# A change to a kernel

A Trainium2 kernel in Tile. Each change is traced through the code before it is run; then its result is given, and at the end why.

## The inputs

From the reference program:

~~~python
D_MODEL = 1024
BATCH = 1
SEQ = 256
DEPTH = 2
N_A_LAYERS = DEPTH // 2
N_B_LAYERS = DEPTH - N_A_LAYERS
HEAD_DIM = 64
A_HEADS = D_MODEL // (2 * HEAD_DIM)
A_VDIM = 2 * HEAD_DIM
A_QK_WIDTH = A_HEADS * 2 * HEAD_DIM
A_V_WIDTH = A_HEADS * A_VDIM
B_HEADS = D_MODEL // HEAD_DIM
B_WIDTH = B_HEADS * HEAD_DIM
FFN_HIDDEN = 256 * ((8 * D_MODEL // 3 + 255) // 256)
BLOCK_Q = 128
NUM_BUCKETS = 32
MAX_DISTANCE = 128
N_MOD = 9
EPS = 1e-6
DEPTH_2 = 1
N_MEM = 256
SC_WIDTH = D_MODEL
SC_KERNEL = 3
CF_WIDTH = D_MODEL
CF_KERNEL = 31
XA_HEADS = 4
XA_HEAD_DIM = D_MODEL // XA_HEADS
PEER_HEADS = 8
PEER_NKEYS = 128
PEER_TOPK = 16
PEER_QDIM = 256
PEER_HALF = PEER_QDIM // 2
PEER_EXPERTS = PEER_NKEYS * PEER_NKEYS
PEER_CHUNK = 128
IN_COLS = 3 * SC_WIDTH + 2 * CF_WIDTH + 2 * D_MODEL
_drawn_inputs = setup_inputs
def setup_inputs(seed=0):
    out = dict(first_inputs(seed))
    for name, value in second_inputs(seed + 1).items():
        if name != "x":
            out[name + "_2"] = value
    return out
def setup_inputs(seed=0):
    import zlib
    import numpy as np
    out = dict(_drawn_inputs(seed))
    spreads = {}
    factors = {'norm_g': 3.036,
     'a_lambda': 4.542,
     'a_subln_g': 3.97,
     'kv_ada_b': 3.365,
     'kv_norm_g': 4.913,
     'cf_b_pw1_2': 4.069,
     'cf_conv_b_2': 2.688,
     'cf_ln_g_2': 3.91,
     'cf_ln_b_2': 4.441,
     'cf_b_pw2_2': 3.095,
     'norm_xa_g_2': 8.0,
     'norm_mem_g_2': 7.204,
     'final_norm_g_2': 8.036,
     'norm_peer_g_2': 8.0,
     'peer_u_2': 2.673}
    for name, (base, spread) in spreads.items():
        noise = np.random.default_rng([zlib.crc32(name.encode()), seed]).standard_normal(out[name].shape)
        drawn = base * np.exp(spread * noise) if base else spread * noise
        out[name] = __import__('jax').numpy.asarray(drawn.astype(out[name].dtype))
    for name, factor in factors.items():
        out[name] = (out[name] * factor).astype(out[name].dtype)
    return out
~~~

## The kernel

This version passes the check below. Parts that the changes do not touch are left out, as marked.

~~~python
import math
from contextlib import ExitStack, nullcontext
import numpy as np
import concourse.bass as bass
import concourse.tile as tile
from concourse import mybir
from concourse._compat import with_exitstack
F32 = mybir.dt.float32
F32R = mybir.dt.float32r
BF16 = mybir.dt.bfloat16
U32 = mybir.dt.uint32
AF = mybir.ActivationFunctionType
ALU = mybir.AluOpType
PSUM = bass.MemoryType.PSUM
D = 1024
T = 256
KT = 8
FH = 2816
FKT = FH // 128
TE = T + 2
EPS = 1e-6
BIG = 1e30
NEG = -3.0e38
NB = 32
LAM0 = 0.8 - 0.6 * math.exp(-0.3 * 0)
VEC = {}
_n = 0
for _name, _cnt in (
    ("norm_g", 48), ("ada_b", 144), ("kv_ada_b", 16), ("kv_norm_g", 8), ("final_g", 8),
    ("norm_mix_g_2", 8), ("cf_b_pw1_2", 16), ("sc_conv_w_2", 24), ("cf_conv_w_2", 248),
    ("cf_conv_b_2", 8), ("cf_ln_g_2", 8), ("cf_ln_b_2", 8), ("cf_b_pw2_2", 8),
    ("norm_xa_g_2", 8), ("norm_mem_g_2", 8), ("norm_peer_g_2", 8), ("a_subln_g", 1),
):
    VEC[_name] = (_n, _cnt)
    _n += _cnt
NVEC = _n
def t5_bucket(rel):
    n = np.maximum(rel, 0)
    me = NB // 2
    nf = np.maximum(n, 1).astype(np.float32)
    large = me + (np.log(nf / me) / math.log(128 / me) * (NB - me)).astype(np.int32)
    return np.where(n < me, n, np.minimum(large, NB - 1))
@with_exitstack
def forward(ctx: ExitStack, tc: tile.TileContext, io, out, tap=None):
    nc = tc.nc
    pe, act, dve, pool, sync = nc.tensor, nc.scalar, nc.vector, nc.gpsimd, nc.sync
    const = ctx.enter_context(tc.tile_pool(name="const", bufs=1))
    xp = ctx.enter_context(tc.tile_pool(name="xp", bufs=1))
    hp = ctx.enter_context(tc.tile_pool(name="hp", bufs=1))
    ps = ctx.enter_context(tc.tile_pool(name="ps", bufs=4, space=PSUM))
    wkp = [None]
    BANKS = {"mm": 3, "lg": 2, "pt": 1, "po": 2}
    def bank(tag, shape):
        return ps.tile(shape, F32, tag=tag, name=tag, bufs=BANKS[tag])
    def mm_bank(shape):
        return bank("mm", shape)
    def work(tag, shape, dt=F32, bufs=2, pool_=None):
        return (pool_ or wkp[0]).tile(shape, dt, tag=tag, name=tag, bufs=bufs)
    cst = const.tile([128, 4, 128], F32, name="cst")
    vec = const.tile([128, NVEC], F32, name="vec")
    xT = xp.tile([128, KT, T], F32, name="xT")
    ones0 = const.tile([128, 256], F32, name="ones0")
    ones = ones0[:, 0:128]
    eps_c = const.tile([128, 1], F32, name="eps_c")
    dve.memset(ones0, 0.0)
    dve.memset(ones, 1.0)
    dve.memset(eps_c, EPS)
    ident, flip, tri, iota = (cst[:, i, :] for i in range(4))
    def v(name, i=0, n=1):
        c = VEC[name][0] + i
        return vec[:, c:c + n]
    class Weights:
        def __init__(self, pool_, raw_bufs, bufs):
            self.p, self.rb, self.b = pool_, raw_bufs, bufs
            self.raw = None
        def pieces(self, src, n=2048, whole=(), loads=1):
            raw = self.p.tile([128, 2048], F32, tag="raw", name="raw", bufs=self.rb)
            for i in range(loads):
                c = slice(i * n // loads, (i + 1) * n // loads)
                last_load[0] = sync.dma_start(out=raw[:, c], in_=src[:, c])
            o = 0
            while o < n:
                m = min(1024, n - o)
                yield (raw[:, o:o + m],) if o // 1024 in whole else self.split(raw[:, o:o + m], m)
                o += m
        def split(self, r, m):
            hi = self.p.tile([128, 1024], F32R, tag="whi", name="whi", bufs=self.b)
            lo = self.p.tile([128, 1024], F32R, tag="wlo", name="wlo", bufs=self.b)
            act.activation(hi[:, :m], r, AF.Copy)
            last_split[0] = dve.tensor_tensor(lo[:, :m], r, hi[:, :m], op=ALU.subtract)
            return hi, lo
    background = []
    last_load = [None]
    last_split = [None]
    paced = [False]
    rate = [1.0, 0.0]
    def after(ref):
        return tc.issue_after(ref[0].ins) if ref[0] is not None else nullcontext()
    def step(n=1):
        for _ in range(n):
            while background:
                try:
                    with after(last_split) if paced[0] else nullcontext():
                        next(background[0])
                    break
                except StopIteration:
                    background.pop(0)
    def tick():
        rate[1] += rate[0]
        while rate[1] >= 1.0:
            rate[1] -= 1.0
            step()
    def mm3(o, a, b, start, stop):
        pe.matmul(o, a[0], b[0], start=start, stop=False)
        pe.matmul(o, a[0], b[1], start=False, stop=False)
        pe.matmul(o, a[1], b[0], start=False, stop=stop)
    def tok(h, k, a=0, b=T):
        return h[0][:, k, a:b], h[1][:, k, a:b]
    def blk(piece, k, n=128):
        return piece[0][:, k * n:(k + 1) * n], piece[1][:, k * n:(k + 1) * n]
    def split_into(pair_hi, pair_lo, src, func=AF.Copy, **kw):
        act.activation(pair_hi, src, func, **kw)
        dve.tensor_tensor(pair_lo, src, pair_hi, op=ALU.subtract)
    class Stat:
        def __init__(self, on_pe=False):
            self.ps = bank("po", [128, 2, 128])
            self.acc = None
            self.k = 0
            self.on_pe = on_pe
        def sum(self, sq, first, last_):
            for t in range(2):
                o, b = (self.ps, ones0) if first and t == 0 else (self.ps[:, t, :], ones)
                pe.matmul(o, sq[:, t * 128:(t + 1) * 128], b, start=first and t == 0,
                          stop=last_ and t == 1, skip_group_check=True)
        def add(self, ap, scale=1.0):
            sq = work("sq", [128, T], bufs=3)
            act.activation(sq, ap, AF.Square, scale=scale)
            self.k += 1
            if self.on_pe:
                self.sum(sq, self.k == 1, self.k == KT)
            elif self.k == KT:
                self.sum(self.acc, True, False)
                self.sum(sq, False, True)
            elif self.acc is None:
                self.acc = sq
            else:
                acc = work("sqa", [128, T], bufs=3)
                pool.tensor_tensor(acc, self.acc, sq, op=ALU.add)
                self.acc = acc
        def rstd(self):
            r = work("rstd", [128, 2], bufs=3)
            act.activation(r, self.ps[:, :, 0], AF.Sqrt, scale=1.0 / D, bias=eps_c)
            dve.reciprocal(r, r)
            return r
        def rstd_after(self, r1):
            r = work("rstd", [128, 2], bufs=3)
            dve.tensor_tensor(r, r1, r1, op=ALU.mult)
            dve.tensor_tensor(r, self.ps[:, :, 0], r, op=ALU.mult)
            act.activation(r, r, AF.Sqrt, scale=1.0 / D, bias=eps_c)
            dve.reciprocal(r, r)
            return r
    def along_row(r):
        o = bank("pt", [128, T])
        for t in range(2):
            pe.matmul(o[:, t * 128:(t + 1) * 128], r[:, t:t + 1].to_broadcast([128, 128]), ident,
                      start=True, stop=True)
        return o
    def h_tiles():
        return (hp.tile([128, KT, TE], F32R, tag="hhi", name="hi"), hp.tile([128, KT, TE], F32R, tag="hlo", name="lo"))
    class Norm:
        def __init__(self, a, b=None, h=None):
            self.a, self.b = a, b
            self.h = h_tiles() if h is None else h
            if b is not None and h is None:
                hi, lo = (t[:, :, T:TE] for t in self.h)
                bb = b.unsqueeze(2).to_broadcast([128, KT, 2])
                act.activation(hi, bb, AF.Copy)
                dve.tensor_tensor(lo, bb, hi, op=ALU.subtract)
        def add(self, k):
            hi, lo = tok(self.h, k)
            act.activation(hi, xT[:, k, :], AF.Copy, scale=self.a[:, k:k + 1])
            dve.scalar_tensor_tensor(lo, xT[:, k, :], self.a[:, k:k + 1], hi, op0=ALU.mult, op1=ALU.subtract)
        def scaled_by(self, st, r=None, scale=1.0):
            self.row = along_row(st.rstd() if r is None else r)
            self.row_s = const.tile([128, T], F32, tag="row", name="row", bufs=1)
            act.activation(self.row_s, self.row, AF.Copy, scale=scale)
            return self
        def pair(self, p0, p1, keep=None):
            n = T if self.b is None else TE
            o = [bank(t, [128, n]) for t in ("mm", "lg")]
            for k in range(KT):
                for oo, pp in zip(o, (p0, p1)):
                    mm3(oo, blk(pp, k), tok(self.h, k, 0, n), k == 0, k == KT - 1)
            self.scale(keep)
            res = []
# ... lines 196 to 204 left out
        def scale(self, keep=None, r=None):
            row = self.row if r is None else along_row(r)
            for k in range(KT):
                hi, lo = tok(self.h, k)
                t = work("nt", [128, T], bufs=3) if keep is None else keep[:, k, :]
                dve.scalar_tensor_tensor(t, xT[:, k, :], self.a[:, k:k + 1], row, op0=ALU.mult, op1=ALU.mult)
                if self.b is None:
                    split_into(hi, lo, t)
                else:
                    act.activation(hi, t, AF.Identity, bias=self.b[:, k:k + 1])
                    dve.scalar_tensor_tensor(lo, t, self.b[:, k:k + 1], hi, op0=ALU.add, op1=ALU.subtract)
    def fm_pair(p0, p1, h):
        o = [mm_bank([128, T]), mm_bank([128, T])]
        for k in range(KT):
            for oo, pp in zip(o, (p0, p1)):
                mm3(oo, blk(pp, k), tok(h, k), k == 0, k == KT - 1)
        return o
    def fm_one(p, h, h32=None, n=T):
        o = mm_bank([128, n])
        for k in range(KT):
            if len(p) == 1:
                pe.matmul(o, p[0][:, k * 128:(k + 1) * 128], h32[:, k, :], start=(k == 0), stop=(k == KT - 1))
                continue
            mm3(o, blk(p, k), tok(h, k, 0, n), k == 0, k == KT - 1)
        return o
    def proj_fm(W, name, h, consume, c0=0, c1=None, whole=(), h32=None, ahead=None, norm=None, wide=False):
        src = io[name]
        for c in range(c0, src.shape[0] if c1 is None else c1):
            late = (norm is not None) + (norm is not None or wide) if c == c0 else norm is not None and c == c0 + 1
            it = iter(ahead) if ahead and c == c0 else W.pieces(src[c], whole=() if late else whole)
            if norm is not None and c == c0:
                o = norm.pair(next(it), next(it), keep=h32)
            elif late:
                o = fm_pair(next(it), next(it), h)
            else:
                o = (fm_one(p, h, h32) for p in it)
            for i, oo in enumerate(o):
                consume(2 * c + i, oo)
            tick()
    def proj_tm(W, src, h, dst, scale=None):
        o = [mm_bank([128, T]), mm_bank([128, T])]
        it = W.pieces(src)
        for half in range(2):
            p = next(it)
            for kk in range(4):
                k = half * 4 + kk
                for t in range(2):
                    mm3(o[t], tok(h, k, t * 128, t * 128 + 128),
                        blk(p, kk, 256), k == 0, k == KT - 1)
        for t in range(2):
            act.activation(dst[:, t, :], o[t], AF.Copy, scale=1.0 if scale is None else scale[:, t:t + 1])
        tick()
    wsk = ExitStack()
    wp = wsk.enter_context(tc.tile_pool(name="wp", bufs=1))
    wkp[0] = wsk.enter_context(tc.tile_pool(name="wk", bufs=1))
    W = Weights(wp, 3, 4)
    xkv = wsk.enter_context(tc.tile_pool(name="xkv", bufs=1))
    xa_k = xkv.tile([128, KT, T], F32, name="xa_k")
    xa_v = xkv.tile([128, 2, D], F32, name="xa_v")
    first = ExitStack()
    adap = first.enter_context(tc.tile_pool(name="adap", bufs=1))
    msk = ExitStack()
    memp = msk.enter_context(tc.tile_pool(name="memp", bufs=1))
    act.preload_act_table(AF.Sqrt)
    memT = memp.tile([128, KT, T], F32, name="memT")
    for k in (0, 4):
        sync.dma_start(out=memT[:, k:k + 4, :], in_=io["memT"][:, k:k + 4, :])
        if k == 0:
            sync.dma_start(out=vec, in_=io["vec"])
    mods = {}
    def ada_part(src, chunk0, bias, name):
        acc = const.tile([128, KT], F32, name=f"acc_{name}")
        for c in range(4):
            raw = adap.tile([128, 2, D], F32, tag="araw", name="araw", bufs=2)
            with after(last_load):
                sync.dma_start(out=raw, in_=src[chunk0 + c])
            for i in range(2):
                with after(last_split):
                    dve.tensor_tensor_reduce(
                        out=raw[:, i, :], in0=raw[:, i, :], in1=cb, scale=1.0, scalar=0.0,
                        op0=ALU.mult, op1=ALU.add, accum_out=acc[:, 2 * c + i:2 * c + i + 1])
            if c < 3:
                yield
        m = const.tile([128, KT], F32, name=f"mod_{name}")
        dve.tensor_tensor(m, acc, bias, op=ALU.add)
        kind = name[-3:-1]
        if kind == "sc":
            g = v("kv_norm_g", 0, 8) if name[0] == "k" else v(
                "norm_g", (int(name[0]) * 3 + int(name[-1]) - 1) * 8, 8)
            dve.scalar_tensor_tensor(m, m, 1.0, g, op0=ALU.add, op1=ALU.mult)
        elif kind == "gt" and name[-1] != "2":
            dve.tensor_scalar(m, m, 0.5, None, op0=ALU.mult)
        mods[name] = m
        yield
    def ada_all():
        parts = [f"{k}{n}" for n in (1, 2, 3) for k in ("sh", "sc", "gt")]
        for layer in range(2):
            if layer == 1:
                for i, nm in enumerate(("k_sh1", "k_sc1")):
                    yield from ada_part(io["kv_ada"], 4 * i, v("kv_ada_b", 8 * i, 8), nm)
            for i, nm in enumerate(parts):
                yield from ada_part(io[f"ada{layer}"], 4 * i, v("ada_b", 72 * layer + 8 * i, 8),
                                    f"{layer}_{nm}")
    ada = ada_all()
    background.append(ada)
    def mod(name):
        while name not in mods:
            next(ada)
        return mods[name]
    gm_ = v("norm_mem_g_2", 0, 8)
    hm = [memp.tile([128, KT, T], F32R, name=n) for n in ("mhi", "mlo")]
    st = Stat(on_pe=True)
    for k in range(KT):
        st.add(memT[:, k, :])
        hi, lo = tok(hm, k)
        act.activation(hi, memT[:, k, :], AF.Copy, scale=gm_[:, k:k + 1])
        dve.scalar_tensor_tensor(lo, memT[:, k, :], gm_[:, k:k + 1], hi, op0=ALU.mult, op1=ALU.subtract)
    ahead = list(W.pieces(io["w_xk"][0], loads=2))
    sync.dma_start(out=cst, in_=io["cst"])
    cb = adap.tile([128, D], F32, name="cb")
    sync.dma_start(out=cb, in_=bass.AP(tensor=io["c"].tensor, offset=io["c"].offset, ap=[[0, 128], [1, D]]))
    rm = st.rstd()
    act.activation(cb, cb, AF.Silu)
    rm_row = memp.tile([128, T], F32, name="rm_row")
    act.activation(rm_row, along_row(rm), AF.Copy)
    def xa_k_evac(n, o):
        dve.tensor_tensor(xa_k[:, n, :], o, rm_row, op=ALU.mult)
    proj_fm(W, "w_xk", hm, xa_k_evac, wide=True, ahead=ahead)
    sync.dma_start(out=xT, in_=io["xT"])
    for c in range(4):
        proj_tm(W, io["w_xv"][c], hm, xa_v[:, :, c * 256:(c + 1) * 256], scale=rm)
    msk.close()
    rate[0] = 0.6
    st = Stat(on_pe=True)
    for k in range(KT):
        st.add(xT[:, k, :])
    def residual(n, o, s, st, norm):
        dve.scalar_tensor_tensor(xT[:, n, :], o, s, xT[:, n, :], op0=ALU.mult, op1=ALU.add)
        st.add(xT[:, n, :])
        norm.add(n)
    def ffn(f, norm, gate, following, more=None, done=False):
        with tc.tile_pool(name="ff", bufs=1) as fp:
            ghi = fp.tile([128, FKT, T], F32R, name="ghi")
            glo = fp.tile([128, FKT, T], F32R, name="glo")
            src = io[f"ffn_in{f}"]
            h = norm.h
            for j in range(FKT):
                if f == 0 and j in (4, 6, 8, 10, 12, 14):
                    next(beside)
                it = W.pieces(src[j])
                if j == 0 and not done:
                    og, ou = norm.pair(next(it), next(it))
                elif j < 2:
                    og, ou = fm_pair(next(it), next(it), h)
                else:
                    og = fm_one(next(it), h)
                    ou = fm_one(next(it), h)
                sg = work("sil", [128, T], bufs=2)
                act.activation(sg, og, AF.Silu)
                pr = work("pr", [128, T], bufs=2)
                dve.tensor_tensor(pr, sg, ou, op=ALU.mult)
                split_into(ghi[:, j, :], glo[:, j, :], pr)
                tick()
            tc.keep_in_program_order(act.preload_act_table(AF.Sqrt))
            s = mod(gate)
            st = Stat()
            nxt = following()
            src = io[f"ffn_out{f}"]
            def stream():
                for c in range(src.shape[0]):
                    for p in W.pieces(src[c]):
                        for k in range(8):
                            yield blk(p, k)
                    tick()
            wb = stream()
            for n in range(KT):
                o = mm_bank([128, T])
                for k in range(FKT):
                    mm3(o, next(wb), (ghi[:, k, :], glo[:, k, :]), k == 0, k == FKT - 1)
                residual(n, o, s[:, n:n + 1], st, nxt)
                if more is not None:
                    more.add(xT[:, n, :], scale=v("final_g", n))
        return st, nxt
    def norm_of(sc, sh):
        return Norm(mod(sc), mod(sh))
    ask = ExitStack()
    tbp = ask.enter_context(tc.tile_pool(name="tb", bufs=1))
    dram = ask.enter_context(tc.tile_pool(name="dr", bufs=1, space=bass.MemoryType.DRAM))
    TB = tbp.tile([128, 8, 256], F32, name="TB")
    nlam = tbp.tile([128, 1], F32, name="nlam")
    g08 = tbp.tile([128, 1], F32, name="g08")
    qz = [tbp.tile([128, 2, 256], F32, name=f"qz{i}") for i in range(4)]
    for t in qz:
        pool.memset(t[64:128, 0, :], 0.0)
        pool.memset(t[0:64, 1, :], 0.0)
    def prepare_bias():
        oh = tbp.tile([32, 384], F32, name="oh")
        rb = tbp.tile([32, 8], F32, name="rb")
        lamb = tbp.tile([128, 4, 64], F32, name="lamb")
        la = io["a_lambda"]
        pool.dma_start(out=oh, in_=io["t5"])
        pool.dma_start(out=rb, in_=io["rel_bias"])
        pool.dma_start(out=lamb, in_=bass.AP(tensor=la.tensor, offset=la.offset, ap=[[0, 128], [64, 4], [1, 64]]))
        mrow = tbp.tile([8, 384], F32, name="mrow")
        pool.memset(mrow[:, 0:256], 0.0)
        pool.memset(mrow[:, 256:384], BIG)
        yield
        pf = bank("lg", [8, 384])
        pe.matmul(pf, rb, oh, start=True, stop=True)
        dve.scalar_tensor_tensor(mrow, pf, -1.0, mrow, op0=ALU.mult, op1=ALU.add)
        line = dram.tile([8, 384], F32, name="line")
        pool.dma_start(out=line, in_=mrow)
        for q in range(4):
            yield
            rows = dram.tile([2, 128, 384], F32, name=f"rows{q}")
            pool.dma_start(out=rows, in_=line[2 * q:2 * q + 2, :].unsqueeze(1).to_broadcast([2, 128, 384]))
            pool.dma_start(out=TB[:, 2 * q:2 * q + 2, :],
                           in_=bass.AP(tensor=rows.tensor, offset=rows.offset + 127,
                                       ap=[[383, 128], [128 * 384, 2], [1, 256]]))
        yield
        lj = tbp.tile([128, 64], F32, name="lj")
        ls = tbp.tile([128, 2], F32, name="ls")
# ... lines 427 to 429 left out
        dve.tensor_scalar(g08, v("a_subln_g"), 1.0 - LAM0, None, op0=ALU.mult)
        yield
        act.activation(ls, ls, AF.Exp)
        dve.tensor_tensor(nlam, ls[:, 1:2], ls[:, 0:1], op=ALU.subtract)
        dve.tensor_scalar(nlam, nlam, -LAM0, None, op0=ALU.add)
        yield
    norm = norm_of("0_sc1", "0_sh1")
    norm.scale(r=st.rstd())
    beside = prepare_bias()
    next(beside)
    st, norm = ffn(0, norm, "0_gt1", lambda: norm_of("0_sc2", "0_sh2"), done=True)
    if tap:
        tap("x_ffn0", xT)
    next(beside)
    rate[0] = 0.4
    with tc.tile_pool(name="aa", bufs=1) as ap_:
        h = norm.scaled_by(st).h
        V = ap_.tile([128, 2, D], F32, name="V")
        ohi = ap_.tile([128, 8, 256], F32R, name="ohi")
        olo = ap_.tile([128, 8, 256], F32R, name="olo")
        qk = {}
        def a_q(n, o):
            t = qz[n % 4]
            for m in range(2):
                rows = slice(m * 64, m * 64 + 64)
                act.activation(t[rows, m, :], o[rows, :], AF.Copy, scale=-0.125)
            qk["q", n] = t
        def a_k(n, o):
            t = ap_.tile([128, 256], F32, tag="kT", name="kT", bufs=4)
            act.activation(t, o, AF.Copy)
            qk["k", n] = t
        def a_head(hd, ss):
            qT, kT = qk.pop(("q", hd)), qk.pop(("k", hd))
            e = ap_.tile([128, 2, 384], F32, tag="e", name="e", bufs=2)
            nmx = ap_.tile([128, 4], F32, tag="nmx", name="nmx", bufs=2)
            s = ap_.tile([128, 4], F32, tag="sm", name="sm", bufs=2)
            for m in range(2):
                lg = bank("lg", [128, 384])
                pe.matmul(lg[:, 0:128], qT[:, m, 0:128], kT[:, 0:128], start=True, stop=True)
                pe.matmul(lg[:, 128:384], qT[:, m, 128:256], kT, start=True, stop=True)
                for t, (a, b) in enumerate(((0, 128), (128, 384))):
                    c = 2 * m + t
                    dve.tensor_tensor_reduce(
# ... lines 473 to 478 left out
            rs = ap_.tile([128, 4], F32, tag="rs", name="rs", bufs=2)
            dve.reciprocal(rs, s)
            dve.tensor_scalar(rs[:, 2:4], rs[:, 2:4], nlam, None, op0=ALU.mult)
            w = ap_.tile([128, 384], F32, tag="w", name="w", bufs=2)
            for t, (a, b) in enumerate(((0, 128), (128, 384))):
                dve.tensor_scalar(e[:, 1, a:b], e[:, 1, a:b], rs[:, 2 + t:3 + t], None, op0=ALU.mult)
                dve.scalar_tensor_tensor(w[:, a:b], e[:, 0, a:b], rs[:, t:t + 1], e[:, 1, a:b],
# ... lines 486 to 489 left out
            wT = ap_.tile([128, 384], F32, tag="wT", name="wT", bufs=2)
            act.activation(wT, pt, AF.Copy)
            po = bank("po", [128, 2, 128])
            cols = slice(hd * 128, hd * 128 + 128)
            pe.matmul(po[:, 0, :], wT[:, 0:128], V[:, 0, cols], start=True, stop=True)
            pe.matmul(po[:, 1, :], wT[:, 128:256], V[:, 0, cols], start=True, stop=False)
            pe.matmul(po[:, 1, :], wT[:, 256:384], V[:, 1, cols], start=False, stop=True)
            o = ap_.tile([128, 2, 128], F32, tag="on", name="on", bufs=4)
            act.activation(o, po, AF.Copy)
            for t in range(2):
                jk = work("sq", [128, T], bufs=3)
                act.activation(jk[:, :128], o[:, t, :], AF.Square, accum_out=ss[:, (hd % 2) * 2 + t:(hd % 2) * 2 + t + 1])
            return o
        def a_out(hd, o, rr):
            for t in range(2):
                c = (hd % 2) * 2 + t
                dve.tensor_scalar(o[:, t, :], o[:, t, :], rr[:, c:c + 1], None, op0=ALU.mult)
            pt = bank("po", [128, 256])
            for t in range(2):
                pe.transpose(pt[:, t * 128:(t + 1) * 128], o[:, t, :], ident)
            act.activation(ohi[:, hd, :], pt, AF.Copy, scale=g08)
            dve.scalar_tensor_tensor(olo[:, hd, :], pt, g08, ohi[:, hd, :], op0=ALU.mult, op1=ALU.subtract)
        def a_v(c):
            proj_tm(W, io["a_v"][c], h, V[:, :, c * 256:(c + 1) * 256])
        late = []
        for g in range(4):
            proj_fm(W, "a_q", h, a_q, g, g + 1, norm=norm if g == 0 else None)
            proj_fm(W, "a_k", h, a_k, g, g + 1, wide=(g == 0))
            if g == 0:
                a_v(0)
            if g < 3:
                a_v(g + 1)
            ss = ap_.tile([128, 4], F32, tag="ss", name="ss", bufs=2)
# ... lines 523 to 527 left out
            rr = ap_.tile([128, 4], F32, tag="rr", name="rr", bufs=2)
# ... lines 529 to 533 left out
        s = mod("0_gt2")
        st = Stat()
        norm = norm_of("0_sc3", "0_sh3")
        proj_fm(W, "a_w_o", (ohi, olo), lambda n, o: residual(n, o, s[:, n:n + 1], st, norm))
    ask.close()
    if tap:
        tap("x_attn0", xT)
    rate[0] = 0.56
    st, norm = ffn(1, norm.scaled_by(st), "0_gt3", lambda: norm_of("k_sc1", "k_sh1"))
    rate[0] = 0.4
    if tap:
        tap("x_l0", xT)
    bsk = ExitStack()
    bp = bsk.enter_context(tc.tile_pool(name="bp", bufs=1))
    kA = bp.tile([128, 16, T], F32, name="kA")
    vB = bp.tile([128, 2, D], F32, name="vB")
    FN = bp.tile([16, T], F32, name="FN")
    pool.memset(kA[64:128], 0.0)
    pool.memset(kA[64:66], 1.0)
    r = st.rstd()
    with tc.tile_pool(name="kvp", bufs=1) as kp:
        hk = norm.scaled_by(st, r).h
        fg = kp.tile([128, KT, 16], F32, name="fg")
        fgh = kp.tile([128, KT, 16], F32R, name="fgh")
        fgl = kp.tile([128, KT, 16], F32R, name="fgl")
        fb = kp.tile([16, 1], F32, name="fb")
        sync.dma_start(out=fg, in_=io["fgate_w"])
        sync.dma_start(out=fb, in_=io["fgate_b"])
        split_into(fgh, fgl, fg)
        def k_evac(n, o):
            for i in range(2):
                act.activation(kA[0:64, 2 * n + i, :], o[64 * i:64 * i + 64, :], AF.Copy)
        proj_fm(W, "kv_k", hk, k_evac, norm=norm)
        z = mm_bank([16, T])
        for k in range(KT):
            mm3(z, (fgh[:, k, :], fgl[:, k, :]), tok(hk, k), k == 0, k == KT - 1)
        zb = kp.tile([16, T], F32, name="zb")
        dve.tensor_scalar(zb, z, fb, None, op0=ALU.add)
        az = kp.tile([16, T], F32, name="az")
        act.activation(az, zb, AF.Abs)
        act.activation(az, az, AF.Exp, scale=-1.0)
        act.activation(az, az, AF.Ln, bias=1.0)
        dve.scalar_tensor_tensor(zb, zb, 0.0, az, op0=ALU.min, op1=ALU.subtract)
        lft = kp.tile([128, 2, 16], F32, name="lft")
        pl = bank("lg", [128, 2, 16])
# ... lines 579 to 581 left out
        pc = bank("lg", [16, T])
        pe.matmul(pc[:, 0:128], lft[:, 0, :], tri, start=True, stop=True)
        pe.matmul(pc[:, 128:256], lft[:, 0, :], ones, start=True, stop=False)
        pe.matmul(pc[:, 128:256], lft[:, 1, :], tri, start=False, stop=True)
        FT = kp.tile([16, T], F32, name="FT")
        dve.tensor_copy(FT, pc)
        dve.tensor_scalar(FN, pc, -1.0, None, op0=ALU.mult)
        sync.dma_start(out=kA[64:65, :, :], in_=FT)
        for c in range(4):
            proj_tm(W, io["kv_v"][c], hk, vB[:, :, c * 256:(c + 1) * 256])
    norm = Norm(mod("1_sc1"), mod("1_sh1"), h=norm.h)
    norm.scale(r=r)
    rate[0] = 0.6
    st, norm = ffn(2, norm, "1_gt1", lambda: norm_of("1_sc2", "1_sh2"), done=True)
    rate[0] = 0.4
    if tap:
        tap("x_ffn2", xT)
        tap("FN", FN)
    with tc.tile_pool(name="ba", bufs=1) as ap_:
        h = norm.scaled_by(st).h
        ohi = ap_.tile([128, KT, 256], F32R, name="bohi")
        olo = ap_.tile([128, KT, 256], F32R, name="bolo")
        mask = ap_.tile([128, 256], F32, name="mask")
        pool.memset(mask[:, 0:128], 0.0)
        dve.tensor_tensor(mask[:, 128:256], tri, ident, op=ALU.subtract)
        dve.tensor_scalar(mask[:, 128:256], mask[:, 128:256], BIG, None, op0=ALU.mult)
        qA = ap_.tile([128, 16, T], F32, name="qA")
        pool.memset(qA[64:128], 0.0)
        pool.memset(qA[64:66], 1.0)
        sync.dma_start(out=qA[65:66, :, :], in_=FN)
        def b_q(n, o):
            for i in range(2):
                act.activation(qA[0:64, 2 * n + i, :], o[64 * i:64 * i + 64, :], AF.Copy, scale=-0.125)
        def b_pair(n):
            po = bank("po", [128, 2, 2, 128])
            o = ap_.tile([128, 2, 128], F32, tag="on", name="on", bufs=2)
            cols = slice(n * 128, n * 128 + 128)
            for i in range(2):
                hd = 2 * n + i
                lg = bank("lg", [128, 384])
                pe.matmul(lg[:, 0:128], qA[:, hd, 0:128], kA[:, hd, 0:128], start=True, stop=True)
                pe.matmul(lg[:, 128:384], qA[:, hd, 128:256], kA[:, hd, :], start=True, stop=True)
                e = ap_.tile([128, 384], F32, tag="e", name="e", bufs=3)
                nmx = ap_.tile([128, 2], F32, tag="nmx", name="nmx", bufs=3)
                s_ = ap_.tile([128, 2], F32, tag="sm", name="sm", bufs=3)
                for t, (a, b) in enumerate(((0, 128), (128, 384))):
                    dve.tensor_tensor_reduce(
                        out=e[:, a:b], in0=lg[:, a:b], in1=mask[:, 128 - a if t == 0 else 0:256], scale=1.0, scalar=BIG,
# ... lines 630 to 636 left out
                wT = ap_.tile([128, 384], F32, tag="wT", name="wT", bufs=2)
                act.activation(wT, pt, AF.Copy)
                pe.matmul(po[:, i, 0, :], wT[:, 0:128], vB[:, 0, cols], start=True, stop=True)
                pe.matmul(po[:, i, 1, :], wT[:, 128:256], vB[:, 0, cols], start=True, stop=False)
                pe.matmul(po[:, i, 1, :], wT[:, 256:384], vB[:, 1, cols], start=False, stop=True)
                d = slice(i * 64, i * 64 + 64)
                for t in range(2):
                    dve.tensor_scalar(o[:, t, d], po[:, i, t, d], s_[:, t:t + 1], None, op0=ALU.mult)
            pt = bank("po", [128, 256])
            for t in range(2):
                pe.transpose(pt[:, t * 128:(t + 1) * 128], o[:, t, :], ident)
            act.activation(ohi[:, n, :], pt, AF.Copy)
            dve.tensor_tensor(olo[:, n, :], pt, ohi[:, n, :], op=ALU.subtract)
        for g in range(4):
            proj_fm(W, "b_w_q", h, b_q, g, g + 1, norm=norm if g == 0 else None, wide=(g == 1))
            b_pair(2 * g)
            b_pair(2 * g + 1)
        tc.keep_in_program_order(act.preload_act_table(AF.Sqrt))
        s = mod("1_gt2")
        st = Stat()
        norm = norm_of("1_sc3", "1_sh3")
        proj_fm(W, "b_w_o", (ohi, olo), lambda n, o: residual(n, o, s[:, n:n + 1], st, norm))
    bsk.close()
    if tap:
        tap("x_attn1", xT)
    gfm = const.tile([128, KT], F32, name="gfm")
    dve.tensor_tensor(gfm, v("final_g", 0, 8), v("norm_mix_g_2", 0, 8), op=ALU.mult)
    rate[0] = 0.2
    norm.scaled_by(st)
    st2 = Stat()
    st, norm = ffn(3, norm, "1_gt3", lambda: Norm(gfm), more=st2)
    rate[0] = 1.0
    first.close()
    background.clear()
# ... lines 671 to 673 left out
    def residual2(n, o, st, norm):
        dve.tensor_tensor(xT[:, n, :], o, xT[:, n, :], op=ALU.add)
        st.add(xT[:, n, :])
        norm.add(n)
    with tc.tile_pool(name="cv", bufs=1) as cp:
        h32 = cp.tile([128, KT, T], F32, name="h32")
        h = norm.scaled_by(st, r12).h
        cf = cp.tile([128, KT, 288], F32, name="cf")
        cfc = cp.tile([128, KT, T], F32, name="cfc")
        scx = cp.tile([128, KT, 258], F32, name="scx")
        gsc = cp.tile([128, KT, T], F32, name="gsc")
        gcf = cp.tile([128, KT, T], F32, name="gcf")
        pool.memset(cf[:, :, 0:30], 0.0)
        pool.memset(scx[:, :, 0:2], 0.0)
        ready = [0]
        def conv_cf():
            for i0 in range(0, KT, 2):
                while i0 + 1 >= ready[0]:
                    yield
                for j in range(31):
                    for i in (i0, i0 + 1):
                        w, o = v("cf_conv_w_2", i * 31 + j), cfc[:, i, :]
                        if j == 0:
                            dve.tensor_scalar(o, cf[:, i, 0:T], w, v("cf_conv_b_2", i), op0=ALU.mult, op1=ALU.add)
                            continue
                        dve.scalar_tensor_tensor(o, cf[:, i, j:j + T], w, o, op0=ALU.mult, op1=ALU.add)
                        yield
        held = {}
        def cf_evac(n, o):
            i = n // 2
            if n % 2 == 0:
                held["a"] = o
                return
            sg = work("sil", [128, T], bufs=2)
            act.activation(sg, o, AF.Sigmoid, bias=v("cf_b_pw1_2", 8 + i))
            dve.scalar_tensor_tensor(cf[:, i, 30:30 + T], held["a"], v("cf_b_pw1_2", i), sg,
                                     op0=ALU.add, op1=ALU.mult)
            ready[0] = i + 1
            step(4)
        def scx_evac(n, o):
            i = n // 2
            if n % 2 == 0:
                t = work("pr", [128, T], bufs=2)
                act.activation(t, o, AF.Copy)
                held["c"] = t
                return
            dve.tensor_tensor(scx[:, i, 2:2 + T], held["c"], o, op=ALU.mult)
            step(6)
        yhi = cp.tile([128, KT, T], F32R, tag="phi", name="yhi", bufs=2)
        ylo = cp.tile([128, KT, T], F32R, tag="plo", name="ylo", bufs=2)
        def scb_evac(i, o):
            t = cp.tile([128, T], F32, tag="sct", name="sct", bufs=2)
            act.activation(t, scx[:, i, 0:T], AF.Copy, scale=v("sc_conv_w_2", i * 3))
            for j in (1, 2):
                dve.scalar_tensor_tensor(t, scx[:, i, j:j + T], v("sc_conv_w_2", i * 3 + j), t,
                                         op0=ALU.mult, op1=ALU.add)
            dve.tensor_tensor(t, t, o, op=ALU.mult)
            split_into(yhi[:, i, :], ylo[:, i, :], t)
            step(4)
        def gate_evac(n, o):
            act.activation((gsc if n < 8 else gcf)[:, n % 8, :], o, AF.Sigmoid)
            step(4)
        conv = conv_cf()
        background.append(conv)
        proj_fm(W, "w_cf", h, cf_evac, norm=norm, h32=h32)
        proj_fm(W, "w_scx", h, scx_evac, whole=(1,), h32=h32)
        proj_fm(W, "w_scb", h, scb_evac, whole=(1,), h32=h32)
        proj_fm(W, "w_gate", h, gate_evac, 0, 4, whole=(1,), h32=h32)
        proj_fm(W, "w_gate", h, gate_evac, 4, 8)
        def sc_out(n, o):
            dve.tensor_tensor(gsc[:, n, :], gsc[:, n, :], o, op=ALU.mult)
            step(4)
        for _ in conv:
# ... lines 747 to 751 left out
        mu = cp.tile([128, T], F32, name="mu")
        act.activation(mu, pm, AF.Copy, scale=1.0 / D)
        st = Stat(on_pe=True)
        for i in range(KT):
            dve.tensor_tensor(cfc[:, i, :], cfc[:, i, :], mu, op=ALU.subtract)
            st.add(cfc[:, i, :])
        r = along_row(st.rstd())
        chi = cp.tile([128, KT, T], F32R, tag="phi", name="chi", bufs=2)
        clo = cp.tile([128, KT, T], F32R, tag="plo", name="clo", bufs=2)
        for i in range(KT):
            t = work("nt", [128, T], bufs=3)
            dve.tensor_tensor(t, cfc[:, i, :], r, op=ALU.mult)
            act.activation(cfc[:, i, :], t, AF.Silu, scale=v("cf_ln_g_2", i), bias=v("cf_ln_b_2", i))
            split_into(chi[:, i, :], clo[:, i, :], cfc[:, i, :])
        proj_fm(W, "sc_w_out", (yhi, ylo), sc_out)
        mhi = cp.tile([128, KT, T], F32R, tag="phi", name="mhi", bufs=2)
        mlo = cp.tile([128, KT, T], F32R, tag="plo", name="mlo", bufs=2)
# ... lines 769 to 773 left out
        def pw2(n, o):
            dve.scalar_tensor_tensor(gcf[:, n, :], o, v("cf_b_pw2_2", n), gcf[:, n, :], op0=ALU.add, op1=ALU.mult)
            dve.tensor_tensor(gcf[:, n, :], gcf[:, n, :], gsc[:, n, :], op=ALU.add)
            split_into(mhi[:, n, :], mlo[:, n, :], gcf[:, n, :])
        proj_fm(W, "cf_w_pw2", (chi, clo), pw2, wide=True)
        st = Stat()
# ... lines 780 to 785 left out
    with tc.tile_pool(name="xa", bufs=1) as ap_:
        pw = ctx.enter_context(tc.tile_pool(name="pw", bufs=1, side="right"))
        ohi = ap_.tile([128, KT, 256], F32R, name="xohi")
        olo = ap_.tile([128, KT, 256], F32R, name="xolo")
        qs = {}
        def x_q(n, o):
            t = ap_.tile([128, 256], F32, tag="qT", name="qT", bufs=4)
            dve.tensor_tensor(t, o, norm.row_s, op=ALU.mult)
            qs[n] = t
        def x_head(hd):
# ... lines 796 to 800 left out
            nmx = ap_.tile([128, 2], F32, tag="nmx", name="nmx", bufs=2)
            dve.tensor_reduce(nmx, lg, axis=mybir.AxisListType.X, op=ALU.max, negate=True)
            e = ap_.tile([128, 2, T], F32, tag="e", name="e", bufs=2)
            s_ = ap_.tile([128, 2], F32, tag="sm", name="sm", bufs=2)
# ... lines 805 to 813 left out
            wT = ap_.tile([128, 2, T], F32, tag="wT", name="wT", bufs=2)
# ... lines 815 to 825 left out
        st = Stat()
# ... lines 827 to 833 left out
    NI = 128
    MID = 64
    with tc.tile_pool(name="pe0", bufs=1) as p0:
        W = Weights(pw, 2, 3)
        S0 = p0.tile([128, MID, T], F32, name="S0")
        sel3 = p0.tile([128, 3, T], F32, name="sel3")
        def experts_u(e0, e1, evac):
            for c in range(e0 // 2, e1 // 2):
                for i, p in enumerate(W.pieces(io["peer_u"][c])):
                    evac(2 * c + i, fm_one(p, h))
        with tc.tile_pool(name="tk", bufs=1) as tk:
            wkp[0] = tk
            sk = tk.tile([128, 2, 128], F32, name="sk")
            sync.dma_start(out=sk, in_=io["subkeys"])
            SC = tk.tile([128, 2, 16, 128], F32, name="SC")
            tops = tk.tile([128, 2, 16, 16], F32, name="tops")
            topi = tk.tile([128, 2, 16, 16], U32, name="topi")
            todo = []
            qs = []
            def scores():
                n, q = qs.pop()
                pss = bank("lg", [128, 2, 128])
                for t in range(2):
                    pe.matmul(pss[:, t, :], q[:, t * 128:(t + 1) * 128], sk[:, n % 2, :], start=True, stop=True)
                act.activation(SC[:, :, n, :], pss, AF.Copy)
                todo.append(n)
            def q_evac(n, o):
                q = tk.tile([128, T], F32, tag="pq", name="pq", bufs=2)
                act.activation(q, o, AF.Copy)
                if qs:
                    scores()
                qs.append((n, q))
                step(1)
            def top16(src, val, idx):
                dve.max(out=val[:, 0:8], in_=src)
                dve.max_index(out=idx[:, 0:8], in_max=val[:, 0:8], in_values=src)
                dve.match_replace(out=src, in_to_replace=val[:, 0:8], in_values=src, imm_value=NEG)
                dve.max(out=val[:, 8:16], in_=src)
                dve.max_index(out=idx[:, 8:16], in_max=val[:, 8:16], in_values=src)
            def topk():
# ... lines 874 to 880 left out
                for t in range(2):
                    tv = tops[:, t].rearrange("p (h w) k -> p h w k", w=2)
                    ca = tk.tile([128, 8, 112], F32, tag="ca", name="ca", bufs=1)
# ... lines 884 to 890 left out
                    fs = tk.tile([128, 8, 16], F32, tag="fs", name="fs", bufs=1)
                    fi = tk.tile([128, 8, 16], U32, tag="fi", name="fi", bufs=1)
# ... lines 893 to 895 left out
                    topf = tk.tile([128, 16, 16], F32, tag="topf", name="topf", bufs=1)
                    dve.tensor_copy(topf, topi[:, t])
                    bits = tk.tile([128, 4, 8, 16], U32, tag="bits", name="bits", bufs=1)
# ... lines 899 to 901 left out
                    ab = tk.tile([128, 2, 8, 16], F32, tag="ab", name="ab", bufs=1)
# ... lines 903 to 907 left out
                    res = tk.tile([128, 3, 128], F32, tag="res", name="res", bufs=1)
                    tf = topf.rearrange("p (h w) k -> p h w k", w=2)
                    for which in range(2):
                        eq = tk.tile([128, 8, 16, 16], F32, tag="eq", name="eq", bufs=1)
# ... lines 912 to 922 left out
                    gs = tk.tile([128, 8], F32, tag="gs", name="gs", bufs=1)
# ... lines 924 to 936 left out
            def evac0(i, o):
                act.activation(S0[:, i, :], o, AF.Gelu)
                if qs:
                    scores()
                step(1)
# ... lines 942 to 947 left out
        with tc.tile_pool(name="pe1", bufs=1) as p1:
            wkp[0] = p1
            S1 = p1.tile([128, NI - MID, T], F32, name="S1")
            def group(g, m):
                pg = bank("lg", [128, 4, 128])
                for j in range(4):
                    t = 4 * g + j
                    A = p1.tile([128, 128], F32, tag="va", name="ohA", bufs=4)
                    B = p1.tile([128, 128], F32, tag="vb", name="ohB", bufs=4)
# ... lines 957 to 973 left out
            def evac1(i, o):
                tau = 4 * done[0]
                k = i - MID
                if tau < T:
                    act.activation(S1[:, k, tau:], o[:, tau:], AF.Gelu)
                if tau > 0:
                    t = work("sil", [128, T], bufs=1)
                    act.activation(t[:, :tau], o[:, :tau], AF.Gelu)
                    dve.tensor_tensor(S1[:, k, :tau], S1[:, k, :tau], t[:, :tau], op=ALU.mult)
                if done[0] < 64:
                    group(done[0], i + 1)
                    done[0] += 1
# ... lines 986 to 989 left out
            xtok = hp.tile([128, 2, D], F32, tag="hhi", name="xtok")
# ... lines 991 to 997 left out
            def values(e, t, ds, pq, p):
                st_, sp_ = e == 0, e == NI - 1
                for lh, rh, s0, s1 in ((pq[0], p[0], st_, False), (pq[0], p[1], False, False),
                                       (pq[1], p[0], False, sp_)):
                    for d in ds:
                        pe.matmul(acc[t][d], lh, rh[:, d * 512:(d + 1) * 512], start=s0, stop=s1)
            def products(e, t):
                a = S0[:, e, :] if e < MID else S1[:, e - MID, :]
                ph = p1.tile([128, 128], F32R, tag="va", name="vph", bufs=4)
                pl = p1.tile([128, 128], F32R, tag="vb", name="vpl", bufs=4)
                split_into(ph, pl, a[:, t * 128:(t + 1) * 128])
                return ph, pl
            LAST = 2
# ... lines 1011 to 1019 left out
            fin = W.p.tile([128, D], F32, tag="whi", name="fin", bufs=3)
# ... lines 1021 to 1023 left out
            jk = W.p.tile([128, D], F32, tag="wlo", name="jk", bufs=3)
            pq = {(e, t): products(e, t) for t in range(2) for e, _ in held}
            for t in range(2):
                y = W.p.tile([128, D], F32, tag="raw", name="y", bufs=2)[:, :D]
                s2 = p1.tile([128, 4], F32, tag="s2", name="s2", bufs=2)
# ... lines 1029 to 1044 left out
def _cols(a):
    a = np.asarray(a)
    return np.ascontiguousarray(a.reshape(-1, 128).T)
def _fm(w):
    n = w.shape[1]
    a = w.reshape(8, 128, n // 256, 2, 128).transpose(2, 1, 3, 0, 4)
    return np.ascontiguousarray(a).reshape(n // 256, 128, 2048)
def _tm(w):
    n = w.shape[1]
    a = w.reshape(8, 128, n // 256, 256).transpose(2, 1, 0, 3)
    return np.ascontiguousarray(a).reshape(n // 256, 128, 2048)
def _pairs(a, b):
    k, n = a.shape
    w = np.stack([a.reshape(k, n // 128, 128), b.reshape(k, n // 128, 128)], axis=2)
    return w.reshape(k, 2 * n)
def _ffn_out(w):
    a = w.reshape(FKT, 128, 8, 128).transpose(2, 0, 1, 3).reshape(8 * FKT // 16, 16, 128, 128)
    return np.ascontiguousarray(a.transpose(0, 2, 1, 3)).reshape(8 * FKT // 16, 128, 2048)
def _ada(w):
    n = w.shape[1]
    return np.ascontiguousarray(w.reshape(D, n // 256, 2, 128).transpose(1, 3, 2, 0))
# ... lines 1066 to 1118 left out
def program(arrays):
    import concourse.bacc as bacc
    nc = bacc.Bacc("TRN2", target_bir_lowering=False, num_devices=1)
    io = {n: nc.dram_tensor(n, a.shape, mybir.dt.from_np(a.dtype), kind="ExternalInput").ap()
          for n, a in arrays.items()}
    out = nc.dram_tensor("out", (T, D), F32, kind="ExternalOutput").ap()
    with tile.TileContext(nc) as tc:
        forward(tc, io, out)
    return nc
def kernel(**inputs):
    from concourse.bass_utils import run_bass_kernel_spmd
    arrays = layout(inputs)
    nc = program(arrays)
    r = run_bass_kernel_spmd(nc, [arrays], core_ids=[0])
    return r.results[0]["out"].reshape(1, T, D)
~~~

## The check

Each version is built for the chip and then run in the instruction-level simulator with its race detector on. The run must end, and the outputs must be finite and agree with the reference within bounds. A version can fail by a data race, a semaphore race, a deadlock, NaN or inf, wrong values, a read of memory that it has not written, or a refusal by the build. The simulator fills memory that was never written with NaN and refuses most reads of bytes that still belong to an earlier tile. Tile gives a tile its slot at its first write; tiles of one tag take their slots in the order in which the code first writes them, while other ready work may be reordered; a deadlock over slots is found when the kernel is built.

## Change 1, to the kernel above

~~~diff
--- before.py
+++ after.py
@@ -265,12 +265,16 @@
     adap = first.enter_context(tc.tile_pool(name="adap", bufs=1))
     msk = ExitStack()
     memp = msk.enter_context(tc.tile_pool(name="memp", bufs=1))
+    memT = memp.tile([128, KT, T], F32, name="memT")
+    gm_ = memp.tile([128, KT], F32, name="gm")
+    c0 = VEC["norm_mem_g_2"][0]
+    sync.dma_start(out=gm_, in_=io["vec"][:, c0:c0 + 8])
+    raw0 = W.p.tile([128, 2048], F32, tag="raw", name="raw", bufs=3)
+    r0, w0 = (a.rearrange("p (i k c) -> p i k c", i=2, c=128) for a in (raw0, io["w_xk"][0]))
+    for k in range(0, KT, 2):
+        sync.dma_start(out=memT[:, k:k + 2, :], in_=io["memT"][:, k:k + 2, :])
+        act.dma_start(out=r0[:, :, k:k + 2, :], in_=w0[:, :, k:k + 2, :])
     act.preload_act_table(AF.Sqrt)
-    memT = memp.tile([128, KT, T], F32, name="memT")
-    for k in (0, 4):
-        sync.dma_start(out=memT[:, k:k + 4, :], in_=io["memT"][:, k:k + 4, :])
-        if k == 0:
-            sync.dma_start(out=vec, in_=io["vec"])
     mods = {}
     def ada_part(src, chunk0, bias, name):
         acc = const.tile([128, KT], F32, name=f"acc_{name}")
@@ -311,31 +315,58 @@
         while name not in mods:
             next(ada)
         return mods[name]
-    gm_ = v("norm_mem_g_2", 0, 8)
     hm = [memp.tile([128, KT, T], F32R, name=n) for n in ("mhi", "mlo")]
-    st = Stat(on_pe=True)
-    for k in range(KT):
-        st.add(memT[:, k, :])
-        hi, lo = tok(hm, k)
-        act.activation(hi, memT[:, k, :], AF.Copy, scale=gm_[:, k:k + 1])
-        dve.scalar_tensor_tensor(lo, memT[:, k, :], gm_[:, k:k + 1], hi, op0=ALU.mult, op1=ALU.subtract)
-    ahead = list(W.pieces(io["w_xk"][0], loads=2))
-    sync.dma_start(out=cst, in_=io["cst"])
+    w0h, w0l = (memp.tile([128, 2, KT, 128], F32R, name=n) for n in ("w0h", "w0l"))
+    msq = memp.tile([128, KT, T], F32, name="msq")
+    def xa_k_evac(n, o):
+        act.activation(xa_k[:, n, :], o, AF.Copy)
+    o01 = [mm_bank([128, T]) for _ in range(2)]
+    for kk in range(0, KT, 2):
+        act.activation(w0h[:, :, kk:kk + 2, :], r0[:, :, kk:kk + 2, :], AF.Copy)
+        for k in (kk, kk + 1):
+            hi, lo = tok(hm, k)
+            act.activation(hi, memT[:, k, :], AF.Copy, scale=gm_[:, k:k + 1])
+            dve.scalar_tensor_tensor(lo, memT[:, k, :], gm_[:, k:k + 1], hi, op0=ALU.mult, op1=ALU.subtract)
+            if k == kk:
+                dve.tensor_tensor(w0l[:, :, kk:kk + 2, :], r0[:, :, kk:kk + 2, :], w0h[:, :, kk:kk + 2, :],
+                                  op=ALU.subtract)
+            for i in range(2):
+                mm3(o01[i], (w0h[:, i, k, :], w0l[:, i, k, :]), tok(hm, k), k == 0, k == KT - 1)
+    for n, o in enumerate(o01):
+        xa_k_evac(n, o)
     cb = adap.tile([128, D], F32, name="cb")
-    sync.dma_start(out=cb, in_=bass.AP(tensor=io["c"].tensor, offset=io["c"].offset, ap=[[0, 128], [1, D]]))
+    def beside_memory():
+        sync.dma_start(out=cb, in_=bass.AP(tensor=io["c"].tensor, offset=io["c"].offset, ap=[[0, 128], [1, D]]))
+        sync.dma_start(out=vec, in_=io["vec"])
+        yield
+        act.activation(cb, cb, AF.Silu)
+        sync.dma_start(out=cst, in_=io["cst"])
+        sync.dma_start(out=xT, in_=io["xT"])
+        for k in range(KT):
+            act.activation(msq[:, k, :], memT[:, k, :], AF.Square)
+            if k:
+                pool.tensor_tensor(msq[:, 0, :], msq[:, 0, :], msq[:, k, :], op=ALU.add)
+        yield
+    beside = beside_memory()
+    rate[0] = 0.0
+    proj_fm(W, "w_xk", hm, xa_k_evac, 1, 2)
+    next(beside)
+    next(beside)
+    rate[0] = 1.34
+    proj_fm(W, "w_xk", hm, xa_k_evac, 2, 3)
+    proj_fm(W, "w_xk", hm, xa_k_evac, 3, 4)
+    st = Stat()
+    st.sum(msq[:, 0, :], True, True)
     rm = st.rstd()
-    act.activation(cb, cb, AF.Silu)
     rm_row = memp.tile([128, T], F32, name="rm_row")
     act.activation(rm_row, along_row(rm), AF.Copy)
-    def xa_k_evac(n, o):
-        dve.tensor_tensor(xa_k[:, n, :], o, rm_row, op=ALU.mult)
-    proj_fm(W, "w_xk", hm, xa_k_evac, wide=True, ahead=ahead)
-    sync.dma_start(out=xT, in_=io["xT"])
+    for k in range(KT):
+        pool.tensor_tensor(xa_k[:, k, :], xa_k[:, k, :], rm_row, op=ALU.mult)
     for c in range(4):
         proj_tm(W, io["w_xv"][c], hm, xa_v[:, :, c * 256:(c + 1) * 256], scale=rm)
     msk.close()
     rate[0] = 0.6
-    st = Stat(on_pe=True)
+    st = Stat()
     for k in range(KT):
         st.add(xT[:, k, :])
     def residual(n, o, s, st, norm):
~~~

### Trace

1. Hunks in order.
- Hunk 1 moves `memT` above the table preload and adds `gm_` [128, 8] in `memp`. It adds `raw0` (tag "raw", one of 3 slots) and views `r0`, `w0` of it and of `io["w_xk"][0]`. There are four `sync` loads of `memT` and four `act` loads of `raw0`, and the `vec` load is removed from here.
- Hunk 2, first part, drops the old `gm_` and the on-PE statistic. It adds `w0h`, `w0l` (F32R) and `msq` in `memp`, and a hand-written first projection into two "mm" banks.
- Hunk 2, second part, adds the generator `beside_memory`, which loads `cb`, `vec`, `cst` and `xT` and squares `memT`. Rates become 0.0 and then 1.34, and `w_xk` goes in three calls.
- Hunk 2, last part, builds the memory statistic from `msq` with one `st.sum`, and `xa_k` is scaled afterwards on GpSimd. The statistic of `xT` becomes `Stat()`.

2. Does the weight view match the layout? `_fm` transposes to (n//256, 128, 2, 8, 128), so the 2048 columns run i, k, c. `"p (i k c) -> p i k c", i=2, c=128` gives k = 8. The first trip loads `r0[:, :, 0:2, :]`, the second 2:4, the last 6:8. Together with both i these cover all 2048 columns. The source slice uses the same indices. Each side reduces to 128 rows, 2 blocks and a run of 256 elements, and partitions stay in dim 0. `proj_fm` used `blk(piece, k)` with piece i at columns 1024·i + 128·k, which is `w0h[:, i, k, :]`. The view is right.

3. Can ACT issue these loads? They are plain F32 to F32 copies, with no cast and no accumulate. The Trainium skill's DMA page says copies from ACT use the hardware descriptor generator just as those from SP do. Each engine gets few descriptors, far from 65,535.

4. Is `gm_` the same numbers? `c0 = VEC["norm_mem_g_2"][0]`, and `io["vec"][:, c0:c0 + 8]` is what `v("norm_mem_g_2", 0, 8)` addressed inside `vec`. It is written by its own load before `scale=gm_[:, k:k + 1]`, and Tile orders the two through the tile. That closes.

5. The loop for kk = 0, 2, 4, 6. At kk = 0, ACT writes `w0h[:, :, 0:2, :]`. At k = 0, ACT writes `hi` and DVE writes `lo`, then because `k == kk` DVE writes `w0l[:, :, 0:2, :]`. Then `mm3` runs for i = 0, 1 with start at k = 0. At k = 1 the halves of `w0` already exist. At kk = 4 the same happens for columns 4 and 5. At kk = 6, k = 7 carries `stop`. Every operand is written in the code before it is read.

6. Do the two groups disturb each other's accumulation? `o01` holds two live "mm" tiles, and two live tiles do not share a bank. Each `start=True` therefore clears only its own bank. "mm" has 3 slots, and the next use by `fm_one` takes the third or a freed one after `xa_k_evac(0..1)`. No cycle forms.

7. Operand legality. The ACT copy of `r0` and the DVE subtract have free patterns of 2 blocks by 256 contiguous elements, all SBUF, all starting at partition 0. Both halves are written as F32R by a compute engine, as in `split`. The matmul operands are 128×128 stationary and 128×256 moving. GpSimd touches `msq`, `xa_k` and `rm_row` and, in the statistic of `xT`, the "sq" and "sqa" tiles, all SBUF, so the ban on PSUM is respected.

8. Is anything in `vec`, `cst`, `cb` or `xT` read before its load is traced? `vec` is loaded at the first `next(beside)`, `cst` and `xT` at the second. Besides the in-place Silu of `cb`, the readers of `vec` and `cb` in this stretch are the steps of `ada_part`. The call `proj_fm(W, "w_xk", hm, xa_k_evac, 1, 2)` ends in `tick()` with `rate[0] = 0.0`, so `rate[1]` stays 0 and no step runs. Both `next(beside)` calls follow, including `act.activation(cb, cb, AF.Silu)`. Only then does 1.34 start: the first tick gives one step with 0.34 left. So `cb` is defined and Silu precedes its readers. `ident` is first read by `along_row(rm)`, later. The order closes.

9. Do the second `beside` and the generator's end collide? The generator yields twice and `next` is called twice, so no StopIteration escapes. The name is rebound to `prepare_bias()` before `ffn` uses it. The six ticks at 1.34 (two from `w_xk`, four from `w_xv`) run eight steps, as eight did before. `mod` drives any remaining steps.

10. The statistic. For k = 0 only the square is written. For k = 1..7, GpSimd adds `msq[:, k, :]` into `msq[:, 0, :]`. The output equals the first input exactly, elementwise within each core's own partitions, and Tile carries the dependence. The GpSimd page warns only about reads of another core's partitions. After k = 7 the sum covers all features.

11. `st.sum(msq[:, 0, :], True, True)`: at t = 0 the output is the whole `self.ps` with `ones0`, start true, stop false. Columns 0–127 get the sums and 128–255 get zero, all bits set. At t = 1, `ps[:, 1, :]` with `ones`, start false, adds onto zero, stop true. `rstd` reads `ps[:, :, 0]`. The attributes `k` and `acc` are not needed. The result has tokens on partitions, as before.

12. Does deferring the scale change `xa_k`? Formerly `o * rm_row` was stored. Now `o` is copied for n = 0..7: 0 and 1 by hand, 2–3, 4–5 and 6–7 by the three calls with `consume(2 * c + i, oo)`. Then each block is multiplied by `rm_row` once. With c0 equal to 1, 2, 3 and `norm` and `wide` unset, `late` is 0 and the pieces come from `W.pieces(src[c])`. The values agree up to rounding.

13. Slots of "raw". `raw0` takes the first, w_xk[1] the second, w_xk[2] the third. w_xk[3] needs `raw0` back, whose last reader is the DVE subtract at kk = 6. That depends on nothing later on the `sync` queue, since `memT`, `gm_` and `raw0` are all loaded ahead of it. ACT's Silu waits on the `cb` load, which waits on no slot. No cycle is present.

14. `Stat()` for `xT`: k = 1 keeps `sq`, k = 2..7 chain "sqa" on GpSimd, and k = 8 sums the chain and the last `sq`. "sq" and "sqa" have three slots each, and at most two of a tag are needed at once. The "po" tag has two banks and the memory statistic is already read by `rstd`.

15. Space. `memp` grows from about 25 KiB to about 49 KiB (+8+8+8). After `msk.close()` the same region must hold `tb` (over 20 KiB) plus `ff` (45,056 bytes) with `adap` still open, which is larger than 49 KiB. The peak is therefore set elsewhere, by code that already fits.

16. After `msk.close()`, `rm_row` and `msq` may still have pending GpSimd and PE readers. New tiles in the region of `memp`, such as `qz` and `TB`, wait for the releases that Tile generates from all accessors. ACT function changes (Sqrt preload, Copy, Silu, Square, Sqrt) are covered by the back end's load before each activation that needs one, as the Trainium skill's ScalarE page states.

17. Weighing: no fault was found. The riskiest new access is the delayed load of `vec` and `cb` against the ada steps, and `rate[0] = 0.0` ahead of the first `proj_fm` closes it. The left-out `x_head` reads `xa_k`, whose final contents are unchanged. The forecast is a pass.

Verdict before the run: it passes the check (chance of passing: 88 in 100).

### Result

The version passed the check. It also gave the right result on a Trainium2 chip.

## Why change 1 passed

A near version read memory that it had not written, or went out of bounds:

~~~text
RuntimeError: Attempt to read data for sbuf tensor cb_186 (id: 21) accessed memory that's uninitialized
~~~

From that version to this one:

~~~diff
--- before.py
+++ after.py
@@ -349,8 +349,10 @@
         yield
     beside = beside_memory()
+    rate[0] = 0.0
     proj_fm(W, "w_xk", hm, xa_k_evac, 1, 2)
     next(beside)
+    next(beside)
+    rate[0] = 1.34
     proj_fm(W, "w_xk", hm, xa_k_evac, 2, 3)
-    next(beside)
     proj_fm(W, "w_xk", hm, xa_k_evac, 3, 4)
     st = Stat()
~~~

The place most easily broken is `cb`, which now gets its bytes inside `beside_memory`, while `ada_part` reads it as `in1=cb`. Those reads are traced by `tick()` at the end of each `proj_fm` chunk.

`rate` starts as `[1.0, 0.0]`. In the near version, `proj_fm(W, "w_xk", hm, xa_k_evac, 1, 2)` therefore ends in a tick that runs one step of `ada`, before the first `next(beside)` has traced the load of `cb`. The message, "sbuf tensor cb_186 ... uninitialized", names the tensor but not the reader; of the printed readers of `cb`, Silu is traced after the load, so the reader is that `tensor_tensor_reduce`. Tile orders accesses as the code traces them, so a write traced later cannot protect an earlier read: the rule follows from the code and the message.

In the passing version `rate[0] = 0.0` stands before that call, so `rate[1]` stays 0.0 and no step runs. Two `next(beside)` calls then trace the load and the Silu, and only after them does `rate[0] = 1.34` let steps begin.

The moved second `next(beside)` matters too. In the near version the tick after chunk 2 comes before Silu, so a step there would multiply by the raw `c`. That alone is not run.

The left-out lines do not bear on this.

The trace in hindsight. The forecast was right. Step 8 decided it: it ran the ticks at rate 0.0, found no step before either `next(beside)`, and named the load and Silu of `cb` as what must come first. Step 17 chose that same access as the riskiest, which the near version's failure confirms. Recounted: one step with 0.34 left at the first 1.34 tick, and six ticks giving 8.04, so eight steps, as eight ticks at 1.0 gave before. The byte sums of step 15 also hold: 25 KiB to 49 KiB plus the 32 bytes of `gm_`, and 45,056 for `ff`.

The result settles for this build the doubts on space, the "raw" slots and reuse after `msk.close()`; the chip run gave right values. Step 17 alone names the left-out `x_head`; that it reads `xa_k` is not in the printed lines, and "unchanged" there holds only up to rounding, as step 12 says.

To carry over. When a load or an in-place activation moves into a generator, run the pacing counter by hand from its initial value and check that no background step that reads the tile is traced before the call that advances the generator past both writes.
